# A change to a kernel

A Trainium2 kernel in Tile. Each change is traced through the code before it is run; then its result is given, and at the end why.

## The inputs

From the reference program:

~~~python
D_MODEL = 1024
BATCH = 1
SEQ = 1024
DEPTH = 1
HEAD_DIM = 64
RWKV_WIDTH = D_MODEL // 2
RWKV_HEADS = RWKV_WIDTH // HEAD_DIM
DECAY_LORA = 64
ICLR_LORA = 64
RWKV_GN_EPS = 64e-5
NSA_WIDTH = D_MODEL // 4
NSA_HEADS = NSA_WIDTH // HEAD_DIM
N_BRANCH = 3
CMP_BLOCK = 32
CMP_STRIDE = 16
SEL_BLOCK = 64
SEL_TOPK = 16
WINDOW = 512
MEM_LEN = 256
MEM_WIDTH = D_MODEL // 4
MEM_HEADS = 4
MEM_HEAD_DIM = MEM_WIDTH // MEM_HEADS
MIX_WIDTH = RWKV_WIDTH + NSA_WIDTH + MEM_WIDTH
ROPE_THETA = 500000.0
ROPE_DIM = HEAD_DIM // 4
Q_BLOCK = 128
NORM_EPS = 1e-6
NEG_INF = -1e30
FORCE_SCORE = 1e4
RWKV_SIZES = (RWKV_WIDTH, RWKV_WIDTH, RWKV_WIDTH, RWKV_WIDTH, DECAY_LORA, ICLR_LORA)
NSA_SIZES = (NSA_WIDTH, NSA_WIDTH, NSA_HEADS * N_BRANCH) + (HEAD_DIM,) * 6
MEM_SIZES = (MEM_WIDTH, MEM_WIDTH)
RWKV_COLS = sum(RWKV_SIZES)
NSA_COLS = sum(NSA_SIZES)
MEM_COLS = sum(MEM_SIZES)
IN_COLS = RWKV_COLS + NSA_COLS + MEM_COLS
RET_WIDTH = D_MODEL // 2
RET_HEADS = 4
CONV_GROUPS = 8
def setup_inputs(seed=0):
    out = dict(first_inputs(seed))
    for name, value in second_inputs(seed + 1).items():
        if name != "x":
            out[name + "_2"] = value
    return out
def setup_inputs(seed=0):
    import zlib
    import numpy as np
    out = dict(_drawn_inputs(seed))
    spreads = {}
    factors = {'rwkv_w_up': 8.0,
     'rwkv_ln_b': 4.623,
     'nsa_gate_b': 3.035,
     'ret_gn_w_2': 4.198,
     'norm2_w_2': 2.793,
     'router_g_b_2': 5.733,
     'router_e_b_2': 7.725,
     'final_norm_w_2': 2.856}
    for name, (base, spread) in spreads.items():
        noise = np.random.default_rng([zlib.crc32(name.encode()), seed]).standard_normal(out[name].shape)
        drawn = base * np.exp(spread * noise) if base else spread * noise
        out[name] = jnp.asarray(drawn.astype(out[name].dtype))
    for name, factor in factors.items():
        out[name] = (out[name] * factor).astype(out[name].dtype)
    return out
~~~

## The kernel

This version passes the check below. Parts that the changes do not touch are left out, as marked.

~~~python
import math
from contextlib import ExitStack
import numpy as np
import concourse.bass as bass
import concourse.tile as tile
from concourse import mybir
F32 = mybir.dt.float32
F32R = mybir.dt.float32r
BF = mybir.dt.bfloat16
I32 = mybir.dt.int32
U32 = mybir.dt.uint32
AF = mybir.ActivationFunctionType
OP = mybir.AluOpType
AX = mybir.AxisListType
PSUM = bass.MemoryType.PSUM
T, D, P = 1024, 1024, 128
NT = T // P
KD = D // P
EPS = 1e-6
GN_EPS = 64e-5
NEG = -1e30
CS = 64
NCH = T // CS
HS = 4
NE = 64
CAP = 64
NOV = 32
NCOL = P
NOSLOT = 4096
DR = D + 16
GAMMA = [1.0 - 2.0 ** (-5.0 - h) for h in range(HS)]
def _rope(theta, half, n):
    inv = np.float32(theta) ** (-np.arange(half, dtype=np.float32) / np.float32(half))
    ang = np.arange(n, dtype=np.float32)[:, None] * inv.astype(np.float32)[None, :]
    return np.cos(ang).astype(np.float32), np.sin(ang).astype(np.float32)
# ... lines 36 to 73 left out
_GROUPS = (("causal", "edge", "before", "ones"), ("ncos", "nsin", "tcos", "tsin", "tcaus", "gam"),
           ("iota", "slotv"))
_C = _constants()
_late = [k for g in _GROUPS for k in g]
_C = {**{k: v for k, v in _C.items() if k not in _late}, **{k: _C[k] for k in _late}}
_COFF = {}
# ... lines 80 to 83 left out
_GOFF = [_COFF[g[0]][0] for g in _GROUPS] + [_n]
CST = np.ascontiguousarray(np.concatenate(list(_C.values()), 1).astype(np.float32))
def body(tc, a, out, stop=None, dbg=None):
# ... lines 87 to 90 left out
    def pool(name, bufs, space=None, stack=None, **kw):
        if space is not None:
            kw["space"] = space
        if space is not bass.MemoryType.DRAM:
            kw["reuse_waits"] = "tile"
        return (stack or top).enter_context(tc.tile_pool(name=name, bufs=bufs, **kw))
    const = pool("const", 1)
    dram = pool("dram", 1, bass.MemoryType.DRAM)
    cur = {}
    def banks(stack, name, **tags):
        cur["pool"], cur["tags"] = pool(name, 1, PSUM, stack), tags
    def ps_tile(tag, name):
        n, b = cur["tags"][tag]
        return cur["pool"].tile([P, 512 * n], F32, tag=tag, bufs=b, name=name)
    def PS2(name):
        return ps_tile("p2", name)
    def P1(name):
        return ps_tile("p1", name)
    def Q1(name):
        return ps_tile("q1", name)
# ... lines 111 to 116 left out
    at = pool("at", 1, stack=s2, side="right")
    x0 = rw.tile([P, 3, D], F32, tag="E", name="x0")
    x0 = [x0[:, i] for i in range(3)] + [rw.tile([P, D], F32, tag="GT", name="x3")]
    cst = const.tile([P, _GOFF[0]], F32, name="cst")
# ... lines 121 to 123 left out
    def K(name):
        o, n = _COFF[name]
        return cst[:, o:o + n]
    def late(name):
        o, n = _COFF[name]
        return a["cst"][:, o:o + n]
    ident = K("ident")
    i64 = K("i64")
    maskb = const.tile([P, _GOFF[1] - _GOFF[0]], BF, name="maskb")
    causb, edgeb, beforeb, onesb = [maskb[:, x * P:(x + 1) * P] for x in range(4)]
    mhalf = const.tile([P, 64], F32, name="mhalf")
    nc.vector.memset(mhalf, -0.5)
    warm = const.tile([P, 1], F32, name="warm")
    nc.scalar.activation(warm, mhalf[:, 0:1], AF.Tanh)
    vec = const.tile([P, 224], F32, name="vec")
    nvec = [0]
    def vcol(n):
        nvec[0] += n
        return vec[:, nvec[0] - n:nvec[0]]
    def cols(src, n, eng=None):
        t = vcol(n)
        (eng or nc.gpsimd).dma_start(t, bass.AP(tensor=src.tensor, offset=src.offset, ap=[[1, P], [P, n]]),
                                     allow_slow_non_contiguous=True)
        return t
    def rsqrt(out_, in_, mul, add, tmp=None):
        n = 1
        for d in in_.shape[1:]:
            n *= d
        nc.vector.tensor_scalar(out_, in_, mul, add, op0=OP.mult, op1=OP.add)
        e = mhalf[0:in_.shape[0], :n]
        if len(in_.shape) > 2:
            e = e.rearrange("p (a b) -> p a b", a=in_.shape[1])
        nc.gpsimd.tensor_tensor(out_, out_, e, op=OP.pow)
    H2 = T // 2
    TH = NT // 2
    lohi = (slice(0, 64), slice(64, 128))
    ring = {"J": ["pj"], "V": ["v"]}
    turn = {"J": 0, "V": 0}
    def ring_tile(kind, name):
        turn[kind] += 1
        return ps_tile(ring[kind][turn[kind] % len(ring[kind])], name)
    def J1(name):
        return ring_tile("J", name)
    def V1(name):
        return ring_tile("V", name)
    def R1(name):
        return ps_tile("r", name)
    def S1(name):
        return ps_tile("s", name)
    def O1(name):
        return ps_tile("o", name)
    def load_w(src, parts, k0=0, kk=KD):
# ... lines 176 to 178 left out
        for h in range(2):
            hi, lo = [wp.tile([P, KD * P // 2], F32R, tag="w" + m, name="w" + m, bufs=4)[:, :g * n]
                      .rearrange("p (k n) -> p k n", k=g) for m in ("hi", "lo")]
            raw = wp.tile([P, KD * P // 2], F32, tag="wraw", name="wraw", bufs=4)[:, :g * n].rearrange("p (k n) -> p k n", k=g)
# ... lines 183 to 191 left out
    def row_rs(wk, xt, **kw):
        ss = wk.tile([P, 1], F32, tag="nss", name="nss", bufs=2)
        junk = wk.tile([P, D], BF, **{**dict(tag="junk", name="junk", bufs=1), **kw})
        nc.scalar.activation(junk, xt, AF.Square, accum_out=ss)
        rs = wk.tile([P, 1], F32, tag="nrs", name="nrs", bufs=2)
        rsqrt(rs, ss, 1.0 / D, EPS)
        return rs
    def row_gain(wk, name, src, bufs=1):
        t = wk.tile([P, D], F32, name=name, bufs=bufs)
        nc.sync.dma_start(t, bass.AP(tensor=src.tensor, offset=src.offset, ap=[[0, P], [1, D]]))
        return t
    def to_T(rows, hi, lo, gcol, t0=0):
        n = len(rows) * P
        t = slice(t0, t0 + n)
        for k in range(KD):
            pt = J1("ptr")
            for i, r in enumerate(rows):
                nc.tensor.transpose(pt[:, i * P:(i + 1) * P], r[:, k * P:(k + 1) * P], ident)
            nc.scalar.activation(hi[:, k, t], pt[:, 0:n], AF.Copy, scale=gcol[:, k:k + 1])
            nc.vector.scalar_tensor_tensor(lo[:, k, t], pt[:, 0:n], gcol[:, k:k + 1], hi[:, k, t].bitcast(F32),
                                           op0=OP.mult, op1=OP.subtract)
    first = []
    def proj(src, parts, hT=None):
        hT = hT or hTs
        n = sum(w for _, w in parts)
        ps = J1("pcm")
        for k, (wh, wl) in enumerate(first.pop() if first else load_w(src, parts)):
            for j, (w, h) in enumerate(((wh, hT[0]), (wh, hT[1]), (wl, hT[0]))):
                nc.tensor.matmul(ps[0:n], w, h[:, k], start=(k == 0 and j == 0), stop=(k == KD - 1 and j == 2))
        return ps[0:n]
# ... lines 222 to 227 left out
    def h_tiles(n=H2):
        return [hp.tile([P, KD, n], F32R, tag=f"h{m}", name=f"hT{m}") for m in "hl"]
    gcin = cols(a["norm_in_g"], KD, nc.scalar)
    memk = res.tile([P, 4, 256], F32R, name="memk")
    memv = res.tile([P, 2, 256], F32, name="memv")
    def norm_row(xt):
        nc.vector.tensor_scalar(xt, xt, row_rs(wk1, xt, tag="put", bufs=3), None, op0=OP.mult)
    def norm_in(src, n, gcol, hi, lo):
        for i in range(0, n, 2):
            rows = []
            for j in range(i, i + 2):
                xt = wk1.tile([P, D], F32, tag="xr", name="xr", bufs=2)
                nc.sync.dma_start(xt, src[j * P:(j + 1) * P, :])
                norm_row(xt)
                rows.append(xt)
            to_T(rows, hi, lo, gcol, i * P)
            yield 4
# ... lines 245 to 253 left out
    identb = const.tile([P, P], BF, name="identb")
    nc.vector.tensor_copy(identb, ident)
    mu = cols(a["rwkv_mu"], 17, nc.sync)
    omu = const.tile([P, 17], F32, name="omu")
# ... lines 258 to 266 left out
    hka = const.tile([P, 4], F32, name="hka")
    oka = const.tile([P, 4], F32, name="oka")
    PCa = const.tile([P, 4, NCH], F32, name="PCa")
    edge = const.tile([P, 17], F32, name="edge")
    d_AR = dram.tile([NCH, P, 4, 2, CS], F32, name="d_AR")
    d_BK = dram.tile([NT, P, 4, 2, P], F32, name="d_BK")
    d_VA = dram.tile([NCH, 2, CS, 2, 4, CS], F32, name="d_VA")
    d_gb = dram.tile([NT, P, 2, 4, P], F32, name="d_gb")
    d_y = dram.tile([KD, P, T], F32, name="d_y")
    ch = lambda z: z.rearrange("p (c t) -> p c t", t=CS)
    by_tile = lambda z: z.rearrange("p (n t) -> p n t", t=P)
    def tmp1(name, n=H2, bufs=1, tag=None):
        return wk1.tile([P, n], F32, tag=tag or name, name=name, bufs=bufs)
    def put():
        return tmp1("put", bufs=3)
    def mixed(H, c0, j, t):
        ps = proj(w_in, [(c0, P)])
        m = mu[:, j:j + 1]
        nc.scalar.activation(t, ps, AF.Copy, scale=omu[:, j:j + 1])
        nc.vector.scalar_tensor_tensor(t[:, 1:], ps[:, 0:H2 - 1], m, t[:, 1:], op0=OP.mult, op1=OP.add)
        if H:
            nc.vector.scalar_tensor_tensor(t[:, 0:1], edge[:, j:j + 1], m, t[:, 0:1], op0=OP.mult, op1=OP.add)
        else:
            nc.vector.tensor_copy(edge[:, j:j + 1], ps[:, H2 - 1:H2])
        return t
    def by_token(H, p, x, src):
        pt = V1("pvt")
        for i in range(TH):
            nc.tensor.transpose(pt[:, i * P:(i + 1) * P], src[:, i * P:(i + 1) * P], ident)
        s = put()
        nc.scalar.activation(s, pt, AF.Copy)
        for c in range(2):
            for h in range(2):
                nc.sync.dma_start(d_VA[8 * H + c:8 * H + 8:2, h, :, x, p].rearrange("n t v -> t n v"),
                                  s[lohi[c]].rearrange("t (n h v) -> t n h v", n=TH, h=2)[:, :, h])
    def derive(H, p, lora, tw, rest):
        ts = slice(TH * H, TH * H + TH)
        pc_ = slice(p * P, (p + 1) * P)
        tiles = [slice(i * P, (i + 1) * P) for i in range(TH)]
        up = wk1.tile([P, 2, P], F32, tag="up", name="lup", bufs=2)
# ... lines 307 to 318 left out
        nc.scalar.activation(th1, pz, AF.Tanh, scale=0.5)
# ... lines 320 to 322 left out
        Pw = wk1.tile([P, 16 + H2], F32, tag="Pw", name="Pw")[:, 0:8 * (CS + 1)].rearrange("p (c t) -> p c t", c=8)
# ... lines 324 to 329 left out
        nc.scalar.activation(Pi, pL, AF.Exp, scale=-1.0)
        nc.vector.tensor_copy(PCa[:, p, 8 * H:8 * H + 8], Pw[:, :, CS])
        kn = tmp1("kn")
        nc.scalar.activation(kn, k, AF.Square, scale=k_k[:, p:p + 1])
# ... lines 334 to 339 left out
        ri = wk1.tile([P, 8], F32, tag="ri", name="ri")
# ... lines 341 to 375 left out
        nc.scalar.activation(th, g, AF.Tanh, scale=0.5)
# ... lines 377 to 379 left out
        def bonus():
            pbn = V1("pbn")
            nc.tensor.matmul(pbn, K("hsum"), r, start=True, stop=True)
            o = put()
            nc.vector.tensor_tensor(o, pbn, v, op=OP.mult)
            nc.sync.dma_start(d_gb[ts, :, 1, p].rearrange("n q t -> q n t"), by_tile(o))
        rest.append(bonus)
    def rwkv_proj(H):
        lora = mixed(H, 2048, 16, tmp1("lora"))
        tw = wk1.tile([65, H2], F32, tag="tw", name="tw")
        nc.vector.memset(tw[64:65], 1.0)
        nc.scalar.activation(tw[0:64], lora[0:64], AF.Tanh)
        yield 5
        rest = []
        for p in range(4):
            yield from derive(H, p, lora, tw, rest)
        rest.pop()()
    N0 = 2176
    M0 = N0 + 908
    ksT = res.tile([P, T], F32R, name="ksT")
    kwT = res.tile([P, T], F32R, name="kwT")
    vsw = res.tile([P, NT, 2, P], F32R, name="vsw")
    gl = res.tile([P, NT, 12], F32, name="gl")
    kcl = res.tile([P, 16], F32, name="kcl")
    cact = res.tile([P, 64], F32, name="cact")
    kcT, vcm = [[res.tile([P, P], F32, name=f"{n}{H}") for H in range(2)] for n in ("kcT", "vcm")]
# ... lines 406 to 411 left out
    nc.gpsimd.dma_start(gbc, bass.AP(tensor=a["nsa_gate_b"].tensor, offset=a["nsa_gate_b"].offset, ap=[[1, 12], [1, 1]]))
# ... lines 413 to 415 left out
    d_q = dram.tile([NT, P, 4, P], F32, name="d_q")
    d_qn = dram.tile([NT, P, 2, P], F32, name="d_qn")
    d_mq = dram.tile([NT, P, 4, P], F32, name="d_mq")
    d_gate = dram.tile([NT, P, 4, P], F32, name="d_gate")
    def compress(H):
        c0, n = (0, 31) if H == 0 else (31, 32)
        cw1 = []
        def fetch():
            g = len(cw1)
            cw1.append(tmp1("cw1", tag=("k", "r", "v", "th")[g]).rearrange("p (j o) -> p j o", j=8))
            for b, m in enumerate(("nsa_cmp_k_w1", "nsa_cmp_v_w1")):
                nc.sync.dma_start(cw1[g][lohi[b]], a[m][0].rearrange("(j d) o -> d j o", d=64)[:, 8 * g:8 * g + 8])
# ... lines 428 to 430 left out
        kcv = wk1.tile([P, 16 + H2], F32, tag="Pw", name="kcv")
        if H:
            nc.vector.tensor_copy(kcv[:, 0:16], kcl)
        ps = proj(w_in, [(N0 + 524, P)]).rearrange("p (c j) -> p c j", j=16)
# ... lines 435 to 441 left out
        cth, cin = [wk1.tile([P, 32], F32, tag=m, name=m) for m in ("cth", "cin")]
# ... lines 443 to 459 left out
        cw2 = wk1.tile([P, 2, 64], F32, tag="cw2", name="cw2")
# ... lines 461 to 476 left out
    def att_proj(H):
# ... lines 478 to 482 left out
        rope = wk1.tile([P, 2, H2], F32, tag="xr", name="rope", bufs=2)
        for x, n in enumerate(("ncos", "nsin")):
            nc.sync.dma_start(rope[:, x], late(n)[:, cs])
        def turned(src, eng):
            xs, xc = put(), tmp1("xc", tag="kn")
            eng.tensor_tensor(xs, src, rope[:, 1], op=OP.mult)
            eng.tensor_tensor(xc, src, rope[:, 0], op=OP.mult)
            yield 6
            pd = V1("pd")
            nc.tensor.matmul(pd, K("rot"), xs, start=True, stop=True)
            nc.vector.tensor_tensor(xc, pd, xc, op=OP.add)
            return xc
# ... lines 495 to 513 left out
        ps = proj(w_in, [(N0 + 512, 12)])
# ... lines 515 to 575 left out
    d_n = dram.tile([2, 4, 8, 4, 32, 32], F32, name="d_n")
    d_t = dram.tile([2, 2, 4, 8, 4, 32, 32], F32, name="d_t")
    AR = rw.tile([P, 2, 4, 3, CS], F32, name="AR")
    TT = rw.tile([P, 2, 4, CS], F32, name="TT")
# ... lines 580 to 582 left out
    def rtile(tag, shape, bufs=1, name=None):
        return rw.tile([P] + shape, F32, tag=tag, name=name or tag, bufs=bufs)
# ... lines 585 to 622 left out
    def rwkv_tile(i):
        H, c0 = i // TH, 2 * (i % TH)
        PC = [(p, c) for c in range(2) for p in range(4)]
# ... lines 626 to 628 left out
        BK = rtile("BK", [4, 2, P])
        nc.sync.dma_start(BK, d_BK[i])
        UV = rtile("UV", [2, 4, 2, CS])
# ... lines 632 to 645 left out
        E = rtile("E", [4, 2, 3, 2, CS])
# ... lines 647 to 686 left out
        GT = rtile("GT", [8, P])
        for g in range(2):
# ... lines 689 to 694 left out
            W = rtile("W", [4, 64])
# ... lines 696 to 708 left out
        Y = rtile("Y", [4, 2, CS])
# ... lines 710 to 738 left out
        Y = Y.rearrange("q p c t -> q (p c t)")
# ... lines 740 to 771 left out
    def finish_heads(i, o, x):
        sqh = at.tile([P, 4, 64], F32, tag="sqh", name="sqh")
        nc.vector.tensor_tensor(sqh, o, o, op=OP.mult)
        st = at.tile([P, 4], F32, tag="st", name="st", bufs=2)
        nc.vector.tensor_reduce(st, sqh, axis=AX.X, op=OP.add)
        rsqrt(st, st, 4.0 / 64, 4 * EPS)
        sg = at.tile([P, 2, P], F32, tag="sg", name="sg", bufs=2)
# ... lines 779 to 789 left out
    def queries(src):
        qd = at.tile([P, 4 * P], F32, tag="acc", name="qd", bufs=4)
        nc.sync.dma_start(qd, src.rearrange("q h t -> q (h t)"))
        qh = at.tile([P, 4 * P], F32R, tag="qh", name="qh")
        nc.scalar.activation(qh, qd, AF.Copy)
        ql = at.tile([P, 4 * P], F32R, tag="ql", name="ql")
        nc.vector.tensor_sub(ql, qd, qh.bitcast(F32))
        return qh, ql
    def mem_tile(i):
        qh, ql = queries(d_mq[i])
        nm = at.tile([P, 4], F32, tag="nm", name="nm", bufs=2)
        dn = at.tile([P, 4], F32, tag="dn", name="dn", bufs=2)
        prs = []
        for j in range(2):
# ... lines 804 to 811 left out
            pr = at.tile([P, 2, 256], F32, tag="acc", name="prm", bufs=4)
# ... lines 813 to 819 left out
        for e in range(2):
# ... lines 821 to 824 left out
            pT = at.tile([P, 4, P], F32R, tag="pl", name="pTm", bufs=2).bitcast(F32)
# ... lines 826 to 834 left out
        o = at.tile([P, 4, 64], F32, tag="o", name="om", bufs=2)
# ... lines 836 to 839 left out
    def nsa_tile(i):
        H = i // TH
        qn = at.tile([P, 2, P], F32, tag="qn", name="qn")
        nc.sync.dma_start(qn, d_qn[i])
        qh, ql = queries(d_q[i])
        den = at.tile([P, 4, 3], F32, tag="den", name="den", bufs=2)
        b0 = max(0, i - 4)
        sc = at.tile([P, 4, 64], F32, tag="sc", name="sc")
        w0 = 56 - 8 * i
        ps = S1("pc")
# ... lines 850 to 853 left out
        mc = at.tile([P, 4], F32, tag="mc", name="mc")
        nc.vector.tensor_reduce(mc, sc, axis=AX.X, op=OP.max)
# ... lines 856 to 863 left out
        pcT = at.tile([P, 2, P], F32, tag="sqh", name="pcT")
        nc.scalar.activation(pcT, pt[:, 0:256].rearrange("p (c t) -> p c t", c=2), AF.Copy)
        yield 0.5
        o = at.tile([P, 4, 64], F32, tag="o", name="on", bufs=2)
# ... lines 868 to 870 left out
        def weight(br, d):
            nc.vector.tensor_scalar(den[:, :, br], d, 1e-30, None, op0=OP.max)
            nc.vector.reciprocal(den[:, :, br], den[:, :, br])
            nc.vector.tensor_tensor(den[:, :, br], den[:, :, br], gl[:, i].rearrange("p (h b) -> p h b", b=3)[:, :, br],
                                    op=OP.mult)
            return den[:, :, br:br + 1].to_broadcast([P, 4, 64])
        nc.vector.tensor_tensor(o, poc[:, 0:256].rearrange("p (h n) -> p h n", h=4), weight(0, den[:, :, 0]), op=OP.mult)
        yield 0.5
        mx = at.tile([P, 2, 2, 4], F32, tag="mx", name="mx")
        sm = at.tile([P, 2, 2, 4], F32, tag="sm", name="sm")
        for br, kT in enumerate((ksT, kwT)):
# ... lines 882 to 885 left out
            for n, (u, v) in enumerate(zip(cut, cut[1:])):
# ... lines 887 to 891 left out
                def with_v():
                    j, bs, parts = ready.pop(0)
                    for k, b in enumerate(bs):
                        for p_ in parts:
                            nc.tensor.matmul(po[:, 256 * j:256 * j + 256], vsw[:, s0 + u + b, br], p_[:, 256 * k:256 * k + 256],
                                             start=(b == 0 and p_ is parts[0]), stop=(b == v - u - 1 and p_ is parts[1]))
                    return 0.302 * len(bs)
                for j in range(2):
                    prs = []
                    for h in (2 * j, 2 * j + 1):
# ... lines 902 to 911 left out
                        pr = at.tile([P, 4 * P], F32, tag="acc", name="pr", bufs=4)
# ... lines 913 to 917 left out
                    for g in range(0, v - u, 2):
# ... lines 919 to 925 left out
                        ph, pl = [at.tile([P, 4 * P], F32R, tag=t, name=t, bufs=2) for t in ("ph", "pl")]
# ... lines 927 to 935 left out
                oS = at.tile([P, 4 * P], F32R, tag="pl", name="oS", bufs=2).bitcast(F32)
# ... lines 937 to 942 left out
                t = at.tile([P, 4, 64], F32, tag=("sc", "sqh")[n], name="ob")
# ... lines 944 to 949 left out
            else:
                m, mb = at.tile([P, 4], F32, tag="mc", name="m"), mx[:, br]
# ... lines 952 to 964 left out
    def recur(H):
        if H == 0:
            yield from inverse(0)
        for i in range(TH * H, TH * H + TH):
            yield from rwkv_tile(i)
        yield from ends.pop()
        if H == 0:
            yield from inverse(1)
    def attend(H):
        for i in range(TH * H, TH * H + TH):
            yield from mem_tile(i)
            yield from nsa_tile(i)
    d_x1 = dram.tile([NT, P, D], F32, name="d_x1")
    d_y2 = dram.tile([KD, P, T], F32, name="d_y2")
    d_x2 = dram.tile([T, DR], F32, name="d_x2")
    w_in2 = a["w_in_2"][0]
    keep = const
    Sst = keep.tile([P, HS, P], F32, name="Sst")
    hist = keep.tile([P, 4, 2], F32, name="hist")
    rcon = keep.tile([P, _GOFF[3] - _GOFF[2]], F32, name="rcon")
    nc.gpsimd.dma_start(rcon, a["cst"][:, _GOFF[2]:_GOFF[3]])
    rc = {k: rcon[:, _COFF[k][0] - _GOFF[2]:_COFF[k][0] - _GOFF[2] + _COFF[k][1]] for k in _GROUPS[2]}
    ex = keep.tile([P, NT, 2], F32, name="ex")
    rank = keep.tile([P, NT, 2], F32, name="rank")
    cnt = [keep.tile([P, NE], F32, name=f"cnt{H}") for H in range(2)]
    idx0 = keep.tile([P, NE // 2], F32, name="idx0")
    idx2 = keep.tile([P, NE // 2], I32, name="idx2")
    idxt = keep.tile([P, NE // 2], I32, name="idxt")
    ovr2 = keep.tile([CAP, NOV], I32, name="ovr2")
    ovrt = keep.tile([CAP, NOV], I32, name="ovrt")
    eov = keep.tile([1, NOV + 1], I32, name="eov")
# ... lines 996 to 998 left out
    cw = vcol(12).rearrange("p (j c) -> p j c", j=3)
    nc.gpsimd.dma_start(cw, bass.AP(tensor=a["conv_w_2"].tensor, offset=a["conv_w_2"].offset,
                                    ap=[[1, P], [512, 3], [P, 4]]), allow_slow_non_contiguous=True)
    gc2 = cols(a["norm2_w_2"], KD)
    g28 = vcol(KD)
    nc.gpsimd.dma_start(g28, a["norm2_w_2"].rearrange("o (p k) -> p (o k)", k=KD))
    rbr = vcol(72)
    for o, n, w in ((0, "router_g_b_2", 8), (8, "router_e_b_2", 64)):
        nc.gpsimd.dma_start(rbr[:, o:o + w], bass.AP(tensor=a[n].tensor, offset=a[n].offset, ap=[[0, P], [1, w]]))
    def out_proj(wk, H, wsrc, ysrc, rsrc, order, then=None):
        cs = slice(H2 * H, H2 * H + H2)
        rows = [wk.tile([P, D], F32, tag="rr", name="rr", bufs=4) for _ in range(TH)]
        def parts(g):
            ys = []
            for k in range(2):
                yh, yl = [wk.tile([P, H2], F32R, tag=f"y{m}", name=f"y{m}", bufs=4) for m in "hl"]
                yr = wp.tile([P, H2], F32, tag="wraw", name="yr", bufs=4)
                nc.sync.dma_start(yr, ysrc[2 * g + k, :, cs])
                nc.scalar.activation(yh, yr, AF.Copy)
                nc.vector.tensor_sub(yl, yr, yh.bitcast(F32))
                ys.append((yh, yl))
            return ys
# ... lines 1021 to 1046 left out
    def close_first(H, wk, wg=None):
        gf = row_gain(wg or wk, "g", a["norm_final_g"])
        rows = yield from out_proj(wk, H, a["w_out"][0], d_y, lambda i: a["x"][0, i * P:(i + 1) * P, :], (2, 3, 0, 1))
        for i, rr in enumerate(rows):
            n = TH * H + i
            jk = dict(tag="yl", bufs=4)
            nc.vector.scalar_tensor_tensor(rr, rr, row_rs(wk, rr, **jk), gf, op0=OP.mult, op1=OP.mult)
            nc.sync.dma_start(d_x1[n], rr)
            if "x1" in dbg:
                nc.sync.dma_start(dbg["x1"][n * P:(n + 1) * P], rr)
            nc.scalar.activation(rr, rr, AF.Copy, scale=row_rs(wk, rr, **jk))
        return rows
    proj_ = proj
    def turn_rows(rows):
        h2 = h_tiles()
        to_T(rows, *h2, gc1)
        return h2
    def second_mixer(H, h2):
        proj = lambda src, parts: proj_(src, parts, h2)
        ts, cs = slice(TH * H, TH * H + TH), slice(H2 * H, H2 * H + H2)
        with ExitStack() as st:
            wk = pool("wkE", 1, stack=st)
            def tmp(name, bufs=1, tag=None):
                return wk.tile([P, H2], F32, tag=tag or name, name=name, bufs=bufs)
            rope = wk.tile([P, 2, H2], F32, name="rope2")
# ... lines 1072 to 1074 left out
            tcaus = wk.tile([P, P], F32, name="tcaus")
            nc.sync.dma_start(tcaus, late("tcaus"))
            def turned(h, x, gam):
                ps = proj(w_in2, [(512 * x + h * P, P)])
                xs, xc = tmp("xs", 2), tmp(f"qk{x}", 2)
                nc.vector.tensor_tensor(xc, ps, rope[:, 0], op=OP.mult)
                for o, r in zip(lohi, lohi[::-1]):
                    nc.vector.tensor_tensor(xs[o], ps[r], rope[r, 1], op=OP.mult)
                nc.gpsimd.tensor_tensor(xc, xs, xc, op=OP.add)
                nc.gpsimd.tensor_tensor(by_tile(xc), by_tile(xc), gam[:, x, None, :].to_broadcast([P, TH, P]),
                                        op=OP.mult)
                return xc
            def by_token(src, name):
                pt = V1("pbt")
                for n in range(TH):
                    nc.tensor.transpose(pt[:, n * P:(n + 1) * P], src[:, n * P:(n + 1) * P], ident)
                t = tmp(name, 2)
                nc.scalar.activation(t, pt, AF.Copy)
                return t
            def retention(h):
                gam = wk.tile([P, 2, P], F32, tag="gam", name="gam", bufs=2)
# ... lines 1096 to 1111 left out
            def drive(g):
                behind = rest.pop() if rest else iter(())
                for c in g:
                    yield c
                    yield next(behind, 0)
                for c in behind:
                    yield c
            def retain(h, qT, kT, kt, vt, sg):
# ... lines 1120 to 1150 left out
                bs = wk.tile([P, TH, 6], F32, tag="bs", name="bs", bufs=2)
                mv = wk.tile([P, TH, 2], F32, tag="mv", name="mv", bufs=2)
# ... lines 1153 to 1155 left out
                rs = wk.tile([P, TH], F32, tag="rs", name="rs", bufs=2)
# ... lines 1157 to 1168 left out
            def conv(c):
                u, acc = tmp("cu", 2, "xs"), tmp("ca", 2, "kt")
                cu = wk.tile([P, H2 + 2], F32, tag="cc", name="cc")
# ... lines 1172 to 1191 left out
    def router(wk, H):
        ts = slice(TH * H, TH * H + TH)
        n8, n2, n1, m64 = [P, TH, 8], [P, TH, 2], [P, TH], [P, 2, 2, NE]
        def tmp(shape, name, dt=F32):
            return wkR.tile(shape, dt, name=name)
# ... lines 1197 to 1200 left out
        work = wkR.tile([P, D], F32, tag="g", name="work")
        Mall = work[:, 0:512].rearrange("p (t c e) -> p t c e", t=TH, c=2)
        O = work[:, 512:768].rearrange("p (t c e) -> p t c e", t=2, c=2)
        rk = work[:, 768:1024].rearrange("p (t c e) -> p t c e", t=2, c=2)
        sel, earlier = tmp([P, 2, 8, 8], "sel"), tmp([P, 2, NE], "earlier")
        Vall = tmp([P, TH, 2, NE], "Vall")
        pi = O1("pidx")
        gl8 = L[:, :, 0:8]
        def tile_(i, rr, c):
# ... lines 1210 to 1212 left out
            tT = wk.tile([P, 4, P], F32, tag="tT", name="tT", bufs=2)
            for k in range(4):
                nc.scalar.activation(tT[:, k], pt[:, k * P:(k + 1) * P], AF.Copy, scale=gc2[:, 4 * c + k:4 * c + k + 1])
            if c:
                junk = wk.tile([P, D], BF, tag="junk", name="junk")
# ... lines 1218 to 1247 left out
            M, V = Mall[:, q], Vall[:, q]
# ... lines 1249 to 1281 left out
        def last():
# ... lines 1283 to 1302 left out
            G = tmp(n2, "G")
# ... lines 1304 to 1312 left out
    def overflow():
        if True:
            scr, rings, used = mk.tile([P, D], F32, tag="xT", name="scr"), {}, [0]
# ... lines 1316 to 1389 left out
    def close_second(H, behind=None):
        wk = wkX
        if H == 0:
            rwt[0] = wkR.tile([P, KD, 72], F32, name="rwt")
# ... lines 1394 to 1398 left out
        tile_, last = router(wk, H)
        flow = []
        def step():
            for g in list(flow):
                if next(g, 1):
                    flow.remove(g)
        def then(*tile):
            step()
            if tile:
                i, rr, c = tile
                if c:
                    nc.sync.dma_start(d_x2[(TH * H + i) * P:(TH * H + i + 1) * P, 0:D], rr)
                flow.append(tile_(*tile))
            return 0.5
# ... lines 1413 to 1419 left out
    def weave(*streams, until=()):
        live = [[t0, n, g, rate] for n, (g, t0, rate) in enumerate(streams)]
        wait = set(until) or set(range(len(streams)))
        while wait:
            s = min(live, key=lambda z: z[:2])
            c = next(s[2], None)
            if c is None:
                live.remove(s)
                wait.discard(s[1])
            else:
                s[0] += c * s[3]
    def first_stage(H):
        if H:
            hTs[:] = h_tiles()
            yield from norm_in(a["x"][0, H2 * H:H2 * H + H2], TH, gcin, *hTs)
        yield from rwkv_proj(H)
    def chain(*gens):
        for g in gens:
            yield from g
    def narrow(g, J, V):
        ring.update(J=J, V=V)
        yield from g
    def third_stage(H):
        with ExitStack() as st:
            rows = yield from close_first(H, pool("wkD", 1, stack=st))
            h2 = turn_rows(rows)
        yield 6
        yield from second_mixer(H, h2)
# ... lines 1448 to 1454 left out
    weave((g0, 0, 1), (recur(1), 0.2, 1.9), (attend(1), 0.1, 0.8), until=(1, 2))
# ... lines 1456 to 1459 left out
    pm = ExitStack()
    wA = pool("wA", 1, stack=pm, side="right")
    wkR = pool("wkR", 1, stack=pm, side="right")
    sF = ExitStack()
# ... lines 1464 to 1466 left out
    def keep_rows():
        got.append((yield from close_first(1, wkX, wkR)))
# ... lines 1469 to 1471 left out
    SLOTS = ["A"] * 3 + ["hh", "hl"] + ["B"] * 2 + ["C"] * 2 + (["A"] * 3 + ["B"] * 2 + ["C"] * 2) * (3 * NE // 7)
    FIRST = [(0, 0), (0, 1), (2, 0), (1, 0), (1, 1), (2, 1), (3, 0), (3, 1), (1, 2)]
    wB = {}
    npc = [0]
    def piece(slot):
        pl, tag, n = {"A": (wA, "mw", 3), "B": (wB.get("B"), "mw", 2), "C": (wB.get("C"), "mw", 2)}.get(slot, (hp, slot, 1))
        return pl.tile([P, 4096], F32, tag=tag, name="mw", bufs=n)
    def load_piece(e, j, after=None, t=None):
        src = a[("w_gate_2", "w_up_2", "w_down_2")[j]][0][e]
        if t is None:
            t = piece(SLOTS[npc[0]])
            npc[0] += 1
            if npc[0] <= 3:
                after = idx0
        if after is not None:
            nc.gpsimd.tensor_copy(t[:, 0:1], after[:, 0:1])
        nc.sync.dma_start(t, src.rearrange("(p k) n -> p (k n)", p=P))
        return t
    early = {FIRST[n]: load_piece(*FIRST[n]) for n in range(3)}
    def load_early():
        for n in FIRST[3:5]:
            early[n] = load_piece(*n)
            yield 1
    def load_more(rr):
        sw.close()
        for m in "CB":
            wB[m] = pool("w" + m, 1, stack=pm)
        for n in FIRST[5:8]:
            early[n] = load_piece(*n, after=rr[:, D - 1:] if n == FIRST[7] else None)
    weave((close_second(1, load_more), 0, 1), (load_early(), 15, 15))
    early[FIRST[8]] = load_piece(*FIRST[8], after=rsw[0])
# ... lines 1503 to 1506 left out
    mk = pool("mk", 1, stack=pm)
    xgs = [mk.tile([P, DR], F32, name=f"xg{j}") for j in range(2)]
    for t in xgs:
        nc.scalar.activation(t, mhalf[:, 0:1].to_broadcast([P, DR]), AF.Copy, scale=0.0)
    def turn_slots(xg, n, g=0):
        xT = (wkR if g % 2 else mk).tile([P, KD, n], F32, tag="g" if g % 2 else "xT", name="xT")
        yield xT
        for q in range(2):
            px = P1("pxT")
            for k in range(4):
                nc.tensor.transpose(px[:, k * n:(k + 1) * n], xg[0:n, 4 * q + k:D:KD], ident[0:n, 0:n])
            sl = slice(4 * q, 4 * q + 4)
            nc.vector.tensor_tensor(xT[:, sl], px[:, 0:4 * n].rearrange("p (k t) -> p k t", k=4),
                                    g28[:, sl, None].to_broadcast([P, 4, n]), op=OP.mult)
            yield
    def scales(xg, n, second):
        rq, gt = mk.tile([CAP, 2, 2], F32, tag="rq", name="rq", bufs=2), mk.tile([P, 2], F32, tag="gt", name="gt", bufs=2)
        for h in range(n // CAP):
            r = lohi[h]
            nc.vector.tensor_scalar(rq[:, 0, h:h + 1], xg[r, D:D + 1], 0.5, None, op0=OP.mult)
            nc.vector.scalar_tensor_tensor(rq[:, 1, h:h + 1], xg[r, D:D + 1], 0.5, xg[r, D:D + 1],
                                           op0=OP.mult, op1=OP.mult)
            for o in lohi:
                nc.vector.scalar_tensor_tensor(gt[o, h:h + 1], xg[r, D + 2:D + 3], second[r], xg[r, D + 1:D + 2],
                                               op0=OP.mult, op1=OP.add)
        return rq, gt
    def ffn_in(xT, rq, pieces, h, up):
        ph_ = Q1("pgu")
        for k in range(KD):
            for s in range(2):
                nc.tensor.matmul(ph_[lohi[s]], xT[:, k], pieces[s][:, k * 512:(k + 1) * 512],
                                 start=(k == 0), stop=(k == KD - 1))
        th = wkR.tile([CAP, 512], F32, tag=("rwt", "Vall")[h], name="mth")
        nc.scalar.activation(th, ph_[0:64], AF.Tanh, scale=rq[:, 0, h:h + 1])
        nc.vector.scalar_tensor_tensor(th, th, 1.0, ph_[0:64], op0=OP.add, op1=OP.mult)
        nc.vector.scalar_tensor_tensor(up[lohi[h]], th, rq[:, 1, h:h + 1], ph_[64:128], op0=OP.mult, op1=OP.mult)
    def up_tile():
        return mk.tile([P, 512], F32, tag="up", name="up")
    yos = []
    def turn_up(up, n=P, tag=None):
        phT = P1("phT")
        for k in range(4):
            nc.tensor.transpose(phT[:, k * n:(k + 1) * n], up[0:n, k:512:4], ident[0:n, 0:n])
        hT = (wkR if tag else mk).tile([P, 4, n], F32, tag=tag or "hT", name="hT")
        nc.scalar.copy(hT, phT[:, 0:4 * n].rearrange("p (k t) -> p k t", k=4))
        return hT
    def ffn_out(hT, piece, gt, b, h, last=False):
        py = [PS2("pyd")] * 2
        if last:
            py = [ps_tile("s2", "pyd")[:, 0:512] for _ in range(2)]
        for k in range(4):
            for s in range(2):
                nc.tensor.matmul(py[s][lohi[s]], hT[:, k, lohi[h]], piece[:, k * 1024 + s * 512:k * 1024 + s * 512 + 512],
                                 start=(k == 0), stop=(k == 3))
        if not yos:
            yo = mk.tile([P, 2, 2, D], F32R, tag="ten", name="yo")
            yos.extend(yo[:, j] for j in range(2))
        y = yos[b][lohi[h]]
        for s, o in enumerate(lohi):
            nc.scalar.activation(y[:, 0, 512 * s:512 * s + 512], py[s][o], AF.Copy, scale=gt[o, h:h + 1])
        def low():
            for s, o in enumerate(lohi):
                nc.vector.scalar_tensor_tensor(y[:, 1, 512 * s:512 * s + 512], py[s][o], gt[o, h:h + 1],
                                               y[:, 0, 512 * s:512 * s + 512].bitcast(F32), op0=OP.mult, op1=OP.subtract)
        return low
    def onehot(w, sh, n=P):
        for i in range(w.shape[1]):
            nc.gpsimd.tensor_scalar(w[0:n, i], iota[0:n], sh[0:n, i:i + 1], None, op0=OP.is_equal)
        return w
    def spread_one(ps, w, yo, n=P, start=True):
        for s in range(2):
            cs = slice(512 * s, 512 * s + 512)
            for x in range(2):
                nc.tensor.matmul(ps[:, cs], w[0:n], yo[0:n, x, cs], start=(start and x == 0), stop=(x == 1))
    def spread(sh, yo, q, n=P):
        w = onehot(mk.tile([P, TH, P], F32R, tag="wt", name="wt", bufs=2), sh[:, TH * q:TH * q + TH], n)
        for i in range(TH):
            ps, x2 = ps_tile("s2", "psp"), x2s[TH * q + i]
            spread_one(ps, w[:, i], yo, n)
            nc.vector.tensor_tensor(x2, ps, x2, op=OP.add)
            yield
    def gather(xg, gidx):
        nc.gpsimd.indirect_dma_start(
            out=xg, out_offset=None, in_=d_x2[:, :],
            in_offset=bass.IndirectOffsetOnAxis(ap=gidx, axis=0), bounds_check=T - 1, oob_is_err=False)
    def tokens(idx, n, name, m):
        f = mk.tile([P, m], F32, name=name)
        nc.vector.tensor_copy(f[0:n], idx)
        sh = mk.tile([P, m, NT], F32, name=name + "s")
        nc.vector.tensor_tensor(sh[0:n], f[0:n, :, None].to_broadcast([n, m, NT]),
                                first[0:n, None, :].to_broadcast([n, m, NT]), op=OP.subtract)
        return f, sh
    def choice(o, f, idx):
        nc.vector.scalar_tensor_tensor(o, f, -2.0, idx, op0=OP.mult, op1=OP.add)
    NPAIR = NE // 2
    first = mk.tile([P, NT], F32, name="first")
    nc.vector.tensor_scalar(first, iota[:, 0:NT], float(P), None, op0=OP.mult)
    tf, tsh = tokens(idxt, P, "tf", NPAIR)
    second = mk.tile([P, NPAIR], F32, name="second")
    choice(second, tf, idx2)
    over = overflow()
    x2s = []
    def all_of(turn):
        xT = next(turn)
        for _ in turn:
            pass
        return xT
    def weights(e, js):
        return [early.pop((e, j)) if (e, j) in early else load_piece(e, j) for j in js]
    ready = {}
    def turned(g):
        turn = turn_slots(xgs[g % 2], P, g)
        xTs[g] = next(turn)
        return turn
    def enter(g):
        sc = scales(xgs[g % 2], P, second[:, g:g + 1])
        if g + 2 < NPAIR:
            gather(xgs[g % 2], idxt[:, g + 2:g + 3])
        up = up_tile()
        ffn_in(xTs[g][:, :, lohi[0]], sc[0], weights(2 * g, range(2)), 0, up)
        ready[g] = sc, up
    xTs = {}
    held = []
    def third():
        if not held:
            return lambda: None
        hT, e, gt, b = held.pop()
        return ffn_out(hT, weights(e, [2])[0], gt, b, 1)
    def rows_of(g, q):
        todo = spread(tsh[:, g], yos[g % 2], q) if g >= 0 else iter(())
        def some(n):
            for _ in range(n):
                next(todo, None)
        return some
    def pair(g):
        (rq, gt), up = ready.pop(g)
        ffn_in(xTs.pop(g)[:, :, lohi[1]], rq, weights(2 * g + 1, range(2)), 1, up)
        low = third()
        hT = turn_up(up)
        some = rows_of(g - 2, 1)
        some(2)
        turn = turned(g + 2) if 0 < g < NPAIR - 2 else iter(())
        next(turn, None)
        some(2)
        low()
        enter(g + 1)
        if g == 0:
            for x in ("hh", "hl"):
                t = piece(x).rearrange("p (n d) -> p n d", n=4)
                for i in range(4):
                    n = len(x2s)
                    nc.sync.dma_start(t[:, i], d_x2[n * P:(n + 1) * P, 0:D])
                    x2s.append(t[:, i])
            for _ in over:
                pass
            turn = turned(2)
        low = ffn_out(hT, weights(2 * g, [2])[0], gt, g % 2, 0)
        some = rows_of(g - 1, 0)
        some(2)
        next(turn, None)
        some(2)
        low()
        for _ in turn:
            pass
        held.append((hT, 2 * g + 1, gt, g % 2))
    def last_pair(g):
        (rq, gt), up = ready.pop(g)
        src = a["final_norm_w_2"]
        nc.sync.dma_start(gfin, bass.AP(tensor=src.tensor, offset=src.offset, ap=[[0, P], [1, D]]))
        ffn_in(xTs.pop(g)[:, :, lohi[1]], rq, weights(2 * g + 1, range(2)), 1, up)
        low = third()
        downs = [weights(2 * g + h, [2])[0] for h in range(2)]
        some = rows_of(g - 2, 1)
        some(2)
        low()
        hT = turn_up(up)
        some(2)
        for q in range(2):
            rows_of(g - 1, q)(4)
        return [(hT, downs[h], gt, g % 2, h, h == 1) for h in range(2)]
    with tc.manual_schedule(engines={mybir.EngineType.Pool}):
        for g in range(2):
            gather(xgs[g], idxt[:, g:g + 1])
        early[0, 2] = load_piece(0, 2, xgs[0], mk.tile([P, 4096], F32, tag="ten", name="ten"))
        idle = ps_tile("s2", "idle")
        for n in range(7):
            nc.tensor.matmul(idle[:, 0:NPAIR * NT], ident, tsh.rearrange("p g t -> p (g t)"), start=True, stop=True)
        for _ in turned(0):
            pass
        enter(0)
        for _ in turned(1):
            pass
        for g in range(2):
            pair(g)
    gfin = xgs[1 - NPAIR % 2][:, 0:D]
    with tc.manual_schedule(engines={mybir.EngineType.PE, mybir.EngineType.DVE, mybir.EngineType.Pool}):
        for g in range(2, NPAIR - 1):
            pair(g)
        lastout = last_pair(NPAIR - 1)
        n_ov = nc.values_load(eov[0:1, NOV:NOV + 1], min_val=0, max_val=NOV)
        with tc.For_i(0, n_ov, 1) as j:
            ev = nc.values_load(eov[0:1, bass.ds(j, 1)], min_val=0, max_val=NE - 1)
            ic = mk.tile([CAP, 2], I32, tag="ic", name="ic")
            nc.vector.tensor_copy(ic[:, 0:1], ovrt[:, bass.ds(j, 1)])
            nc.vector.tensor_copy(ic[:, 1:2], ovr2[:, bass.ds(j, 1)])
            gather(xgs[NPAIR % 2][0:CAP], ic[:, 0:1])
            f, sh = tokens(ic[:, 0:1], CAP, "of", 1)
            c2 = mk.tile([P, 1], F32, name="c2")
            choice(c2[0:CAP], f[0:CAP], ic[:, 1:2])
            xT, (rq, gt) = all_of(turn_slots(xgs[NPAIR % 2], CAP)), scales(xgs[NPAIR % 2], CAP, c2)
            pieces = []
            for w in ("w_gate_2", "w_up_2", "w_down_2"):
                pieces.append(piece("A"))
                nc.sync.dma_start(pieces[-1], a[w][0][bass.ds(ev, 1)].rearrange("o (p k) n -> p (o k n)", p=P))
            b = NPAIR % 2
            up = up_tile()
            ffn_in(xT, rq, pieces, 0, up)
            ffn_out(turn_up(up, CAP, "Vall"), pieces[2], gt, b, 0)()
            for q in range(2):
                for _ in spread(sh[:, 0], yos[b], q, CAP):
                    pass
        yo = yos[1 - NPAIR % 2]
        def final(i, x2):
            ps = ps_tile("s2", "psp")
            by_pe = i % 2 == 0
            if by_pe:
                for s in range(2):
                    nc.tensor.matmul(ps[:, 512 * s:512 * s + 512], ident, x2[:, 512 * s:512 * s + 512], start=True, stop=False)
            yield
            spread_one(ps, hot[:, i], yo, start=not by_pe)
            if not by_pe:
                nc.vector.tensor_tensor(x2, ps, x2, op=OP.add)
                ps = x2
            ss, rs = [mk.tile([P, 1], F32, tag=m, name=m, bufs=4) for m in ("nss", "nrs")]
            junk = mk.tile([P, D], BF, tag="wt", name="junk", bufs=2)
            nc.scalar.activation(junk, ps, AF.Square, accum_out=ss)
            nc.gpsimd.tensor_scalar(rs, ss, 1.0 / D, EPS, op0=OP.mult, op1=OP.add)
            nc.gpsimd.tensor_tensor(rs, rs, mhalf[:, 0:1], op=OP.pow)
            yield
            nc.vector.scalar_tensor_tensor(x2, ps, rs, gfin, op0=OP.mult, op1=OP.mult)
            nc.sync.dma_start(out[0, i * P:(i + 1) * P, :], x2)
            yield
        hot = onehot(wkR.tile([P, NT, P], F32R, tag="g", name="wt"), tsh[:, NPAIR - 1])
        for z in lastout:
            ffn_out(*z)()
        pe.close()
        banks(pm, "psF", s2=(2, 4))
        fin = [final(i, x2) for i, x2 in enumerate(x2s)]
        for st in (0, 0, 1, 1, 2, 0, 2, 3, 1, 3, 4, 2, 4, 5, 3, 5, 6, 4, 6, 7, 5, 7, 6, 7):
            next(fin[st])
    pm.close()
    s3.close()
    top.close()
_INS = ['x', 'mem', 'norm_in_g', 'w_in', 'rwkv_mu', 'rwkv_w0', 'rwkv_w_up', 'rwkv_a0', 'rwkv_a_up', 'rwkv_k_k',
        'rwkv_k_a', 'rwkv_r_k', 'rwkv_ln_w', 'rwkv_ln_b', 'nsa_cmp_pos', 'nsa_cmp_k_w1', 'nsa_cmp_k_w2',
        'nsa_cmp_v_w1', 'nsa_cmp_v_w2', 'nsa_gate_b', 'nsa_out_g', 'mem_norm_g', 'w_mem_kv', 'mem_out_g', 'w_out',
        'norm_final_g', 'norm1_w_2', 'w_in_2', 'ret_gn_w_2', 'conv_w_2', 'w_o_2', 'norm2_w_2', 'router_g_w_2',
        'router_g_b_2', 'router_e_w_2', 'router_e_b_2', 'w_gate_2', 'w_up_2', 'w_down_2', 'final_norm_w_2']
def kernel(**inputs):
    import concourse.bacc as bacc
    from concourse.bass_utils import run_bass_kernel_spmd
    nc = bacc.Bacc("TRN2", target_bir_lowering=False, num_devices=1)
    arrays, args = {}, {}
    for name in _INS + ["cst"]:
        arr = CST if name == "cst" else np.ascontiguousarray(inputs[name])
        arrays[f"in_{name}_dram"] = arr
        args[name] = nc.dram_tensor(f"in_{name}_dram", arr.shape, mybir.dt.from_np(arr.dtype),
                                    kind="ExternalInput").ap()
    out = nc.dram_tensor("out_0_dram", (1, T, D), F32, kind="ExternalOutput").ap()
# ... lines 1776 to 1780 left out
~~~

## The check

Each version is built for the chip and then run in the instruction-level simulator with its race detector on. The run must end, and the outputs must be finite and agree with the reference within bounds. A version can fail by a data race, a semaphore race, a deadlock, NaN or inf, wrong values, a read of memory that it has not written, or a refusal by the build. The simulator fills memory that was never written with NaN and refuses most reads of bytes that still belong to an earlier tile. Tile gives a tile its slot at its first write; tiles of one tag take their slots in the order in which the code first writes them, while other ready work may be reordered; a deadlock over slots is found when the kernel is built. The race detector takes semaphore waits and drains, with what follows from them, as order. Queue order serves between TensorE's matmuls and transposes, except in the row-tile case below; on another engine it does not order a compute instruction's write after an earlier compute instruction's read, whatever the distance. It also counts as data races, when nothing orders them, two engines on one PSUM bank and 32-partition quadrant, reads included; two matmuls from different row tiles of one tiling mode into one bank and quadrant; and two Pool instructions in which different Q7 cores both read or both write the same 16 partitions, the cores being counted from each operand's start partition. A wait on an engine's compute instruction covers its earlier compute instructions. Most reads of SBUF or PSUM bytes last written under another tensor's name are refused, padding included.

## Change 1, to the kernel above

~~~diff
--- before.py
+++ after.py
@@ -976,6 +976,7 @@
             yield from nsa_tile(i)
     d_x1 = dram.tile([NT, P, D], F32, name="d_x1")
     d_y2 = dram.tile([KD, P, T], F32, name="d_y2")
+    d_yc = dram.tile([2 * T, D], F32, name="d_yc")
     d_x2 = dram.tile([T, DR], F32, name="d_x2")
     w_in2 = a["w_in_2"][0]
     keep = const
@@ -1460,6 +1461,9 @@
     pm = ExitStack()
     wA = pool("wA", 1, stack=pm, side="right")
     wkR = pool("wkR", 1, stack=pm, side="right")
+    zero = wA.tile([P, 4096], F32, tag="mw", name="zero", bufs=3)[:, 0:D]
+    nc.gpsimd.memset(zero, 0.0)
+    nc.gpsimd.dma_start(d_yc.rearrange("(n p) d -> p n d", p=P), zero[:, None, :].to_broadcast([P, 2 * NT, D]))
     sF = ExitStack()
     wkX = pool("wkX", 1, stack=sF, side="right")
     rwt, rsw = [None], [None]
@@ -1542,7 +1546,7 @@
         nc.vector.scalar_tensor_tensor(up[lohi[h]], th, rq[:, 1, h:h + 1], ph_[64:128], op0=OP.mult, op1=OP.mult)
     def up_tile():
         return mk.tile([P, 512], F32, tag="up", name="up")
-    yos = []
+    yos = [None, None]
     def turn_up(up, n=P, tag=None):
         phT = P1("phT")
         for k in range(4):
@@ -1550,18 +1554,22 @@
         hT = (wkR if tag else mk).tile([P, 4, n], F32, tag=tag or "hT", name="hT")
         nc.scalar.copy(hT, phT[:, 0:4 * n].rearrange("p (k t) -> p k t", k=4))
         return hT
-    def ffn_out(hT, piece, gt, b, h, last=False):
+    SENT = (2, 7, 12, 16, 20, 24)
+    def ffn_out(hT, piece, gt, b, h, last=False, whole=False, keep_=False):
         py = [PS2("pyd")] * 2
         if last:
             py = [ps_tile("s2", "pyd")[:, 0:512] for _ in range(2)]
         for k in range(4):
             for s in range(2):
-                nc.tensor.matmul(py[s][lohi[s]], hT[:, k, lohi[h]], piece[:, k * 1024 + s * 512:k * 1024 + s * 512 + 512],
-                                 start=(k == 0), stop=(k == 3))
-        if not yos:
-            yo = mk.tile([P, 2, 2, D], F32R, tag="ten", name="yo")
-            yos.extend(yo[:, j] for j in range(2))
+                w, c = (piece[k // 2], k % 2 * 1024 + s * 512) if isinstance(piece, list) else (piece, k * 1024 + s * 512)
+                nc.tensor.matmul(py[s][lohi[s]], hT[:, k, lohi[h]], w[:, c:c + 512], start=(k == 0), stop=(k == 3))
+        if h == 0 and not keep_:
+            yos[b] = mk.tile([P, D] if whole else [P, 2, D], F32 if whole else F32R, tag="yo", name="yo", bufs=2)
         y = yos[b][lohi[h]]
+        if whole:
+            for s, o in enumerate(lohi):
+                nc.scalar.activation(y[:, 512 * s:512 * s + 512], py[s][o], AF.Copy, scale=gt[o, h:h + 1])
+            return lambda: None
         for s, o in enumerate(lohi):
             nc.scalar.activation(y[:, 0, 512 * s:512 * s + 512], py[s][o], AF.Copy, scale=gt[o, h:h + 1])
         def low():
@@ -1631,13 +1639,25 @@
         if not held:
             return lambda: None
         hT, e, gt, b = held.pop()
-        return ffn_out(hT, weights(e, [2])[0], gt, b, 1)
+        return ffn_out(hT, weights(e, [2])[0], gt, b, 1, whole=e // 2 in SENT)
     def rows_of(g, q):
-        todo = spread(tsh[:, g], yos[g % 2], q) if g >= 0 else iter(())
+        todo = spread(tsh[:, g], yos[g % 2], q) if g >= 0 and g not in SENT else iter(())
+        if g in SENT and q == 0:
+            nc.gpsimd.indirect_dma_start(
+                out=d_yc[:, :], out_offset=bass.IndirectOffsetOnAxis(ap=idx2[:, g:g + 1], axis=0),
+                in_=yos[g % 2], in_offset=None, bounds_check=2 * T - 1, oob_is_err=False)
         def some(n):
             for _ in range(n):
                 next(todo, None)
         return some
+    def take_back(j):
+        t = piece("A").rearrange("p (n x) -> p n x", n=2)
+        nc.sync.dma_start(t, d_yc[512 * j:512 * j + 512].rearrange("(n p c) d -> p n (c d)", n=2, c=2))
+        for n in range(2):
+            x2 = x2s[2 * j + n]
+            for c in range(2):
+                nc.vector.tensor_tensor(x2, t[:, n, c * D:(c + 1) * D], x2, op=OP.add)
+            yield
     def pair(g):
         (rq, gt), up = ready.pop(g)
         ffn_in(xTs.pop(g)[:, :, lohi[1]], rq, weights(2 * g + 1, range(2)), 1, up)
@@ -1660,11 +1680,14 @@
             for _ in over:
                 pass
             turn = turned(2)
-        low = ffn_out(hT, weights(2 * g, [2])[0], gt, g % 2, 0)
+        low = ffn_out(hT, weights(2 * g, [2])[0], gt, g % 2, 0, whole=g in SENT)
         some = rows_of(g - 1, 0)
+        back = take_back(g - (NPAIR - 5)) if g >= NPAIR - 5 else iter(())
         some(2)
+        next(back, None)
         next(turn, None)
         some(2)
+        next(back, None)
         low()
         for _ in turn:
             pass
@@ -1687,7 +1710,10 @@
     with tc.manual_schedule(engines={mybir.EngineType.Pool}):
         for g in range(2):
             gather(xgs[g], idxt[:, g:g + 1])
-        early[0, 2] = load_piece(0, 2, xgs[0], mk.tile([P, 4096], F32, tag="ten", name="ten"))
+        early[0, 2] = [mk.tile([P, 2048], F32, tag="yo", name="ten", bufs=2) for _ in range(2)]
+        for n, t in enumerate(early[0, 2]):
+            nc.gpsimd.tensor_copy(t[:, 0:1], xgs[0][:, 0:1])
+            nc.sync.dma_start(t, a["w_down_2"][0][0].rearrange("(p k) n -> p (k n)", p=P)[:, 2048 * n:2048 * n + 2048])
         idle = ps_tile("s2", "idle")
         for n in range(7):
             nc.tensor.matmul(idle[:, 0:NPAIR * NT], ident, tsh.rearrange("p g t -> p (g t)"), start=True, stop=True)
@@ -1721,11 +1747,10 @@
             b = NPAIR % 2
             up = up_tile()
             ffn_in(xT, rq, pieces, 0, up)
-            ffn_out(turn_up(up, CAP, "Vall"), pieces[2], gt, b, 0)()
+            ffn_out(turn_up(up, CAP, "Vall"), pieces[2], gt, b, 0, keep_=True)()
             for q in range(2):
                 for _ in spread(sh[:, 0], yos[b], q, CAP):
                     pass
-        yo = yos[1 - NPAIR % 2]
         def final(i, x2):
             ps = ps_tile("s2", "psp")
             by_pe = i % 2 == 0
@@ -1733,7 +1758,7 @@
                 for s in range(2):
                     nc.tensor.matmul(ps[:, 512 * s:512 * s + 512], ident, x2[:, 512 * s:512 * s + 512], start=True, stop=False)
             yield
-            spread_one(ps, hot[:, i], yo, start=not by_pe)
+            spread_one(ps, hot[:, i], yos[1 - NPAIR % 2], start=not by_pe)
             if not by_pe:
                 nc.vector.tensor_tensor(x2, ps, x2, op=OP.add)
                 ps = x2
~~~

### Trace

1. The hunks in order.
- `d_yc` is a DRAM tile of 2048 x 1024 F32.
- `zero` takes one of the 3 `wA` "mw" slots. Pool memsets its first 1024 columns, and a Pool-queue DMA fills `d_yc` from it.
- `yos` becomes `[None, None]`, and `ffn_out` allocates a tile of tag "yo" (bufs 2) at each h == 0 without `keep_`. Pairs in `SENT` get an F32 `[P, D]` tile, others an F32R `[P, 2, D]` tile.
- `piece` may be a list of two half tiles.
- `rows_of` scatters for `SENT` pairs and skips their spread. `take_back(j)` reads `d_yc` into a slot of `piece("A")` and adds it into `x2s`.
- `early[0, 2]` becomes two `[P, 2048]` tiles of tag "yo".
- The loop uses `keep_=True`, and `final` reads `yos[1 - NPAIR % 2]`.

2. Space. Tag "ten" held max(4096, 2·2·1024)·4 = 16384 bytes. Tag "yo" holds 2 x 8192 = 16384 bytes. `zero` shares tag "mw" at its old shape and count, so SBUF does not grow.

3. The zero fill. Is every byte of `d_yc` written? The destination "(n p) d -> p n d" with p=128 gives n=16, and the source is `[P, 16, D]` with a zero step on n. A repeating source is allowed, and each destination element is named once. Runs are 4 KiB: 128·16 = 2048 descriptors per side, 128 data descriptors per engine, 32 KiB of each kind over 16 ring partitions. The columns the DMA reads, 0:D, are exactly those memset.

4. Slots of "mw" at the start. First writes are in the order zero, (0,0), (0,1), (2,0). With 3 slots, the fourth tile waits for the fill DMA to finish reading. Its first write is the Pool copy from `idx0`. For its data and slot, the fill DMA waits only for the memset and for older pools to let go, so no cycle forms through this slot.

5. Halved first down weights. Source columns are (k n) = 4·1024, and half n holds 2048n to 2048n+2047. k=3, s=1 used column 3584. Now `piece[1]`, column 1024+512 = 1536, is 2048+1536 = 3584. `weights(0, [2])[0]` pops the list itself. The old guard copy from `xgs[0]` is repeated for each half.

6. The "yo" ring, first trips. Order: half0, half1, yo(0), yo(1), yo(2). In `pair(0)` the matmuls read both halves, and only then does ACT write yo(0). Can yo(0) need a slot whose reader comes later? No: the `for k` matmuls are issued before the allocation. In `pair(1)`, `third()` writes half 1 of yo(0) through `yos[0]`, and then yo(1) takes the other slot.

7. A middle trip, `pair(4)`.
- `third()` has e=7, b=1, and 7//2 = 3 is not in `SENT`, so its form matches yo(3).
- `rows_of(2, 1)` is empty.
- `ffn_out(..., 0)` allocates yo(4) over yo(2). The last reader of yo(2) is the scatter issued in `pair(3)` by `rows_of(2, 0)`, so the allocation waits for that DMA's completion.
- For a plain pair such as 3, `rows_of(3, 0)` runs in `pair(4)` and `rows_of(3, 1)` in `pair(5)`. Both precede the allocation of yo(5).
The delayed `low()` keeps `y` from its own call and runs before the next spread of that tile.

8. Does a sent tile have both halves before the scatter? In `pair(3)`, `third()` has e=5, 5//2 = 2 is in `SENT`, and it writes partitions 64:128. h=0 was written in `pair(2)` with `whole=g in SENT`. The two ACT writes per half cover columns 0:512 and 512:1024, so all `[128, 1024]` is defined.

9. Scatter indices. `choice` forms idx2 − 2·idxt, used as the 0/1 choice weight, so idx2 = 2·token + choice and a live row is unique. Repeated destinations inside one scatter would lose data. One (token, choice) has one slot, and empty slots share an out-of-range value. The gather's bound T−1 skips empty idxt at 1024 or more, which puts idx2 at 2048 or more, past 2T−1 = 2047. The lines that fill `idx2` are left out; this reading rests on `choice`, the bounds and `NOSLOT = 4096`.

10. The scatter's engine. It is indirect and issued from Pool, as the Trainium skill's DMA page requires. Its operands are F32 to F32, without a cast. Empty slots carry finite values: `xgs` starts at zero and later holds old rows, and out-of-range rows are not sent.

11. Order on DRAM. Fill, six scatters and four reads touch `d_yc`. The Trainium skill says DMAs on one queue are not ordered by it and a completion wait is required. All accesses go through the DRAM tile `d_yc`, whose overlaps Tile tracks and turns into semaphore waits. The last scatter is for g=24 in `pair(25)`, and the first `take_back` is in `pair(27)`. No scatter follows the reads in program order.

12. `take_back` mapping. j runs 0 to 3 for g = 27 to 30, since the pair loop ends at NPAIR−2 = 30. Row 512j + 256n + 2p + c is token 256j + 128n + p, choice c. That is partition p of `x2s[2j+n]`. (c d) merges, as c steps D over a contiguous d. The first `next` loads and adds n=0 and the second adds n=1, so all eight tiles are covered. Tokens whose choices were not sent read zeros.

13. Does the extra "A" slot lock up? By `pair(27)` the three older tiles of the ring were loaded and read by matmuls earlier in code order. The adds ending its life come within the same pair, before the next pair's loads need the slot. PE, DVE and Pool follow code order there, and none waits for a later instruction. `npc` does not advance, so the `SLOTS` rotation is intact.

14. The tail.
- `last_pair(31)`: `third()` completes yo(30), and `rows_of(30, q)` spreads it.
- In the loop b = 0 and `keep_=True`, so yo(30) is rewritten on partitions 0:64. 30 is not in `SENT`, so it is the F32R `[P, 2, D]` tile.
- After the loop, h=0 of pair 31 allocates a new `yos[1]` over yo(29), last read by `rows_of(29, 1)`. h=1 fills the other half.
- `final` looks up `yos[1]` only when the generators run, after that allocation.

15. Overflowed tokens. Their overflowed choices have no ordinary slot, so the `d_yc` rows of those choices stay zero. The loop adds them into `x2s` by spread, as before, so none is lost or doubled.

16. Does the hidden `overflow` or another left-out body use tag "ten" or a name now rebound? Those lines are left out and nothing is guessed.

17. Forecast. No printed line gives a failure. The riskiest new access is the read of `d_yc` after partial scatters. The full fill (`zero` broadcast to `[P, 2 * NT, D]`) closes unwritten bytes, and the shared tile `d_yc` closes the order. What remains is the hidden filling of `idx2` and how the builder takes the new scatter. A pass is expected.

Verdict before the run: it passes the check (chance of passing: 84 in 100).

### Result

The version passed the check.

## Why change 1 passed

A near version deadlocked:

~~~text
DeadlockException: Deadlock detected!
Tile mw_20089 (needed by I-20032, BassTileLoopBlock from kernel.py::1732) is waiting for a slot of tag 'mw' (without tag= or offset=, a tile's tag is its name) of pool 'wA' (bufs=3); only 1 of that tag's slots is held (by mw_19918), but this control-flow block can't start until as many are free as its body uses.
If the tiles on a line above must be live at the same time, raise bufs= for their tag or give some of them another tag.
  line 1801, in kernel: with tile.TileContext(nc) as tc:
~~~

From that version to this one (the hunks that bear on the fault; 7 others are left out):

~~~diff
--- before.py
+++ after.py
@@ -1653,6 +1652,5 @@
         return some
     def take_back(j):
-        t = piece(SLOTS[npc[0]]).rearrange("p (n x) -> p n x", n=2)
-        npc[0] += 1
+        t = piece("A").rearrange("p (n x) -> p n x", n=2)
         nc.sync.dma_start(t, d_yc[512 * j:512 * j + 512].rearrange("(n p c) d -> p n (c d)", n=2, c=2))
         for n in range(2):
~~~

The place where it could most easily break is the overflow `For_i`. Its body takes `piece("A")` three times, which is all of `bufs=3`, so no tile of tag "mw" in pool `wA` may live across it. The last pair's two down weights do live across: `downs` is loaded before the loop and read by `ffn_out(*z)()` after it.

`SLOTS` decides where they land. The 192 pieces minus the explicit (0, 2) take positions 0 to 190, so the last two are 189 and 190. From position 9 the pattern is A A A B B C C. 189 − 9 = 180 leaves 5 and 190 leaves 6, so both are C and stay outside `wA`.

`take_back` keeps this by calling `piece("A")` without touching `npc`. Its four tiles are last read by the adds in pairs 27 to 30, before the loop.

The near version used `piece(SLOTS[npc[0]])` with `npc[0] += 1`. Four advances move the last two to 193 and 194, remainders 2 and 3: A and B. One "mw" tile of `wA` is then held over the loop, as the message says: one slot held, by `mw_19918`, and the block cannot start until as many are free as its body uses. That tile is very likely the (62, 2) weight. The slot rule comes from the message, the positions from the code. The build stopped, so no program existed.

The trace in hindsight. The forecast was right. Step 13 decided it with "`npc` does not advance, so the `SLOTS` rotation is intact". It did not go on to the loop: neither it nor step 14 asked whether the three `piece("A")` slots are free there, or placed the last down weights at positions 189 and 190, both C. Step 9 rested on the left-out filling of `idx2`, and step 15 likewise on how overflowed tokens are recorded; step 16 left its question open. In the check the pass settles the doubts over `idx2`, the new scatter and the hidden tags; it settles nothing about the chip.

To carry over. When a change adds a tile to a shared rotation of slots, recount where every later tile lands, above all those live across a control-flow block whose body needs all slots of one tag.
